# A change to a kernel

A Trainium2 kernel in raw Bass. Each change is traced through the code before it is run; then its result is given, and at the end why.

## The inputs

From the reference program:

~~~python
D_MODEL = 2048
BATCH = 1
SEQ = 256
DEPTH = 1
MEM_LEN = 256
NORM_EPS = 1e-6
DA_HEADS = 8
DA_QK_DIM = 64
DA_V_DIM = 2 * DA_QK_DIM
DA_WIDTH = DA_HEADS * DA_V_DIM
Q_BLOCK = 128
HG_HEADS = 8
HG_DK = 128
HG_DV = 128
HG_WIDTH = HG_HEADS * HG_DV
HG_CHUNK = 64
MIX_WIDTH = DA_WIDTH + HG_WIDTH
DA_Q_COLS = DA_HEADS * 2 * DA_QK_DIM
DA_K_COLS = DA_HEADS * 2 * DA_QK_DIM
DA_V_COLS = DA_WIDTH
HG_KEY_COLS = HG_HEADS * HG_DK
HG_VAL_COLS = HG_HEADS * HG_DV
IN_SIZES = (DA_Q_COLS, DA_K_COLS, DA_V_COLS, HG_KEY_COLS, HG_KEY_COLS, HG_VAL_COLS, HG_VAL_COLS)
IN_COLS = sum(IN_SIZES)
IN_SPLITS = tuple(int(v) for v in np.cumsum(IN_SIZES)[:-1])
REL_BUCKETS = 32
REL_MAX_DIST = 128
CX_HEADS = 4
CX_HEAD_DIM = 128
CX_WIDTH = CX_HEADS * CX_HEAD_DIM
FFN_HIDDEN = ((8 * D_MODEL // 3 + 255) // 256) * 256
N_MIXERS = 2
N_HEADS = 16
HEAD_DIM = 128
N_KV_GROUPS = 4
HEADS_PER_GROUP = N_HEADS // N_KV_GROUPS
CMP_BLOCK = 32
CMP_STRIDE = 16
CMP_HIDDEN = 2 * HEAD_DIM
def setup_inputs(seed=0):
    out = dict(first_inputs(seed))
    for name, value in second_inputs(seed + 1).items():
        if name != "x":
            out[name + "_2"] = value
    return out
def setup_inputs(seed=0):
    import zlib
    import numpy as np
    out = dict(_drawn_inputs(seed))
    spreads = {}
    factors = {'mix_post_g': 3.448,
     'cross_pre_g': 4.381,
     'cross_post_g': 4.263,
     'mem_norm_g': 2.83,
     'ffn_pre_g': 3.685,
     'ffn_post_g': 5.279,
     'da_subln_g': 4.14,
     'hg_onorm_g': 5.927,
     'rel_bias_2': 3.511,
     'mix_norm_g_2': 8.0,
     'ffn_norm_g_2': 6.915,
     'final_norm_g_2': 7.747,
     'cmp_pos_k_2': 8.0,
     'cmp_pos_v_2': 10.162}
    for name, (base, spread) in spreads.items():
        noise = np.random.default_rng([zlib.crc32(name.encode()), seed]).standard_normal(out[name].shape)
        drawn = base * np.exp(spread * noise) if base else spread * noise
        out[name] = __import__('jax').numpy.asarray(drawn.astype(out[name].dtype))
    for name, factor in factors.items():
        out[name] = (out[name] * factor).astype(out[name].dtype)
    return out
~~~

## The kernel

This version passes the check below. Parts that the changes do not touch are left out, as marked.

~~~python
from contextlib import ExitStack
import concourse.bass as bass
from concourse import mybir
F32 = mybir.dt.float32
F32R = mybir.dt.float32r
ALU = mybir.AluOpType
ACT = mybir.ActivationFunctionType
X = mybir.AxisListType.X
P = 128
D = 2048
T = 2
S = T * P
NB = 512
HB = 256
SLOTS = 4
UE = 1024
# ... lines 17 to 19 left out
Q_DA, K_DA, V_DA, F_HG, Q_HG, I_HG, G_HG = (1024 * n for n in range(7))
# ... lines 21 to 25 left out
CX_W = 512
# ... lines 27 to 64 left out
def build(nc, a, out):
    ctx = ExitStack()
    with ctx:
# ... lines 68 to 80 left out
        y_a = at("y_a", [P, 8, T, HB], o_al)
        junk_a = at("junk_a", [P, 2, T, NB], o_ah)
# ... lines 83 to 91 left out
        junk_r = at("junk_r", [P, 2, T, NB], o_r)
        junk_x = at("junk_x", [P, T, D], o_r + 16384)
        y_r = at("y_r", [P, 8, T, HB], o_r + 57344)
# ... lines 95 to 119 left out
        qx = at("qx", [P, T, CX_W], o); o += 4096
# ... lines 121 to 131 left out
        p2 = at("p2", [P, T, IN2], o_r)
# ... lines 133 to 207 left out
        gemms = {
            "in1f": spec(a["w_in"], 8, 2), "in1g": spec(a["w_in"], 8, 2), "in1q": spec(a["w_in"], 8, 4), "in1b": spec(a["w_in"], 8, 6),
            "ckv": spec(a["w_ckv"], 8, 2), "out1h": spec(a["w_out"], 4, 4), "out1": spec(a["w_out"], 4, 4),
            "cq": spec(a["w_cq"], 8, 1), "co": spec(a["w_co"], 2, 4),
            "ff1": spec(a["w_ffn_in"], 8, 22), "fo1": spec(a["w_ffn_out"], 22, 4),
            "in2c": spec(a["nsa_w_in_2"], 8, 2), "in2k": spec(a["nsa_w_in_2"], 8, 4), "cmp": {"units": 20, "chunks": 0},
            "in2q": spec(a["nsa_w_in_2"], 8, 1), "in2r": spec(a["nsa_w_in_2"], 8, 3),
            "out2": spec(a["nsa_w_out_2"], 8, 4),
            "ff2": spec(a["ffn_w_in_2"], 8, 22), "fo2": spec(a["ffn_w_out_2"], 22, 4),
        }
        at_unit, at_pair = 0, [0, 0]
        for name, s in gemms.items():
            s["u0"], s["pair0"] = at_unit, list(at_pair)
# ... lines 221 to 223 left out
            elif name in ("out1h", "in2r"):
# ... lines 225 to 242 left out
        def act_unit(act, cyc, j, n=UE):
            act.wait_ge(raw_full[j % SLOTS], (cyc + j // SLOTS) * 16 + 16)
            act.wait_ge(unit_used, (cyc + j // SLOTS) * SLOTS + j % SLOTS + 1)
            nc.scalar.activation(wh[:, j % SLOTS, 0:n], raw[:, j % SLOTS, 0:n], ACT.Copy).then_inc(hi_done, 1)
        def dve_unit(dve, cyc, j, n=UE):
            dve.wait_ge(hi_done, (cyc + j // SLOTS) * SLOTS + j % SLOTS + 1)
            nc.vector.tensor_tensor(wl[:, j % SLOTS, 0:n], raw[:, j % SLOTS, 0:n],
                                    wh[:, j % SLOTS, 0:n].bitcast(F32), ALU.subtract).then_inc(lo_done, 1)
# ... lines 251 to 262 left out
            ins.then_inc(unit_used, 1)
        def used(s, chunk):
            return SLOTS + s["u0"] + s["units"] * (chunk + 1)
        def cyc_of(s, i):
            return s["u0"] // SLOTS + i * (2 * s["units"] // SLOTS)
        def sp_gemm(sp, name, col=lambda c: c * NB):
            s = gemms[name]
            def body(i, chunks, first):
                for j in range(chunks * s["units"]):
# ... lines 272 to 278 stand in the diff
                for j in range(chunks * s["units"]):
                    if not (first and j < done):
                        act_unit(act, cyc_of(s, i), j)
                    if first and turn:
                        act_lead_in(act, turn, j)
                    if first and held and j == late:
                        held()
                    if first and j in also:
                        also[j]()
                    if j == late and not first:
                        evac(i, -1)
                    if j == s["units"] + late:
                        evac(i, 0)
                if first and turn:
# ... lines 293 to 298 stand in the diff
        def ahead(unit, eng, name, n=AHEAD):
            for j in range(n):
                unit(eng, gemms[name]["u0"] // SLOTS, j)
        def act_copy_out(act, name, dst, norm=None):
            s = gemms[name]
            def evac(i, c):
                chunk = 2 * i + c
                act.wait_ge(unit_used, used(s, chunk))
                if norm is None:
                    nc.scalar.activation(dst(chunk), g[:, 2 * (c % 2):2 * (c % 2) + 2, :], ACT.Copy)\
                      .then_inc(pair_free[c % 2], 1)
                    return
                act.wait_ge(rstd_done, NORM[norm] + 1)
                for t in range(T):
                    ins = nc.scalar.activation(dst(chunk)[:, t, :], g[:, 2 * (c % 2) + t, :], ACT.Copy,
                                               scale=rstd(norm)[:, t:t + 1])
                ins.then_inc(pair_free[c % 2], 1)
            return evac
        def act_squares_out(act, name, post, junk):
            s = gemms[name]
            def evac(i, c):
                chunk = 2 * i + c
                act.wait_ge(unit_used, used(s, chunk))
                for t in range(T):
                    nc.scalar.activation(junk[:, c % 2, t, :], g[:, 2 * (c % 2) + t, :], ACT.Square,
                                         accum_out=ss8[:, t, bass.ds(chunk, 1)]).then_inc(ss_done, 1)
            return evac
        def act_squares_x(act, name, junk):
            s = gemms[name]
            def evac(i, c):
                chunk = 2 * i + c
                act.wait_ge(pair_free[c % 2], s["pair0"][c % 2] + i + (2 if c >= 0 else 1))
                for t in range(T):
# ... lines 332 to 338 stand in the diff
                if first and turn:
                    dve_add_block(dve, turn, 0)
                for j in range(chunks * s["units"]):
                    if not (first and j < done):
                        dve_unit(dve, cyc_of(s, i), j)
                    if first and turn:
                        dve_lead_in(dve, turn, j)
                    if first and j in also:
                        also[j]()
                    if evac and j == late and not first:
                        evac(i, -1)
                    if evac and j == s["units"] + late:
                        evac(i, 0)
# ... lines 352 to 357 stand in the diff
            s = gemms[name]
            def evac(i, c, last=False):
                chunk = 2 * i + c
                dve.wait_ge(ss_done, SS[post] + T * chunk + T)
                if last:
                    link_d(dve, nc.vector.tensor_reduce(ss_y, ss8, X, ALU.add))
                    nc.vector.tensor_scalar(ss_y, ss_y, 1.0 / D, EPS, ALU.mult, ALU.add).then_inc(var_done, 1)
                dve.wait_ge(gb_in, 16 * gains)
                nc.vector.tensor_tensor(y[:, bass.ds(2 * chunk, 2), :, :],
                                        g[:, 2 * (c % 2):2 * (c % 2) + 2, :].rearrange("p t (b n) -> p b t n", b=2),
                                        g_b[:, bass.ds(chunk * NB, NB)].rearrange("p (b o n) -> p b o n", b=2, o=1)
                                        .broadcast_to([P, 2, T, HB]), ALU.mult).then_inc(pair_free[c % 2], 1)
                if last:
                    dve_rstd(dve, post)
                    dve.wait_ge(pair_free[0], s["pair0"][0] + s["chunks"] // 2 + 1)
                    dve.wait_ge(pair_free[1], s["pair0"][1] + s["chunks"] // 2 + 1)
            return evac
        def half_of_mixer(chunk):
            return p1[:, :, bass.ds(chunk * NB + Q_HG, NB)]
        def act_squares_y(act, name, y, junk):
            s = gemms[name]
            def evac(i, c):
                chunk = 2 * i + c
                act.wait_ge(pair_free[c % 2], s["pair0"][c % 2] + i + (2 if c >= 0 else 1))
                for t in range(T):
                    nc.scalar.activation(junk[:, c % 2, t, :].rearrange("p (b n) -> p b n", b=2),
                                         y[:, bass.ds(2 * chunk, 2), t, :], ACT.Square,
                                         accum_out=ss8[:, t, bass.ds(chunk, 1)]).then_inc(ss_done, 1)
            return evac
        def dve_halves_out(dve, name, post, y, gains):
            s = gemms[name]
            def evac(i, c, last=False):
                chunk = 2 * i + c
                yc = y[:, bass.ds(2 * chunk, 2), :, :]
                dve.wait_ge(unit_used, used(s, chunk))
                nc.vector.tensor_tensor(yc, g[:, 2 * (c % 2):2 * (c % 2) + 2, :].rearrange("p t (b n) -> p b t n", b=2),
                                        half_of_mixer(chunk).rearrange("p t (b n) -> p b t n", b=2), ALU.add)\
                  .then_inc(pair_free[c % 2], 1)
                dve.wait_ge(ss_done, SS[post] + T * chunk + T)
                if last:
                    link_d(dve, nc.vector.tensor_reduce(ss_y, ss8, X, ALU.add))
                    nc.vector.tensor_scalar(ss_y, ss_y, 1.0 / D, EPS, ALU.mult, ALU.add).then_inc(var_done, 1)
                dve.wait_ge(gb_in, 16 * gains)
                nc.vector.tensor_tensor(yc, yc, g_b[:, bass.ds(chunk * NB, NB)].rearrange("p (b o n) -> p b o n", b=2, o=1)
                                        .broadcast_to([P, 2, T, HB]), ALU.mult).then_inc(y_scaled, 1)
                if last:
                    dve_rstd(dve, post)
                    dve.wait_ge(y_scaled, 4)
            return evac
        def dve_add_out(dve, name):
            s = gemms[name]
            def evac(i, c, last=False):
                chunk = 2 * i + c
                dve.wait_ge(unit_used, used(s, chunk))
                xc = x[:, :, bass.ds(chunk * NB, NB)]
                nc.vector.tensor_tensor(xc, g[:, 2 * (c % 2):2 * (c % 2) + 2, :], xc, ALU.add).then_inc(pair_free[c % 2], 1)
            return evac
        def pe_gemm(pe, name, hi=None, lo=None, turn=None, also={}):
            s = gemms[name]
            hi, lo = (act_hi, act_lo) if hi is None else (hi, lo)
            def body(i, chunks, first):
                for j in range(chunks * s["units"]):
# ... lines 420 to 424 left out
                    if first and j in also:
                        also[j]()
                    pe_unit(pe, cyc_of(s, i), j, c, hi, lo, 2 * u, u == 0, u == s["units"] - 1)
# ... lines 428 to 431 left out
        for n, parts in (("n1", 2), ("nmem", 2), ("post1", 8), ("ncx", 2), ("postcx", 8), ("nff", 2), ("postff", 8),
                         ("n2", 2), ("nff2", 2), ("nfin", 8)):
# ... lines 434 to 437 left out
        for n, banks in (("n1", 8), ("nmem", 8), ("mixh", 4), ("mix1", 4), ("ncx", 8), ("cx", 2), ("nff", 8), ("ff1", 2 * PAIRS),
                         ("n2", 8), ("mix2", 8), ("nff2", 8), ("ff2", 2 * PAIRS)):
# ... lines 440 to 442 left out
        GAIN = {"n1": 0, "nmem": 1, "ncx": 2, "nff": 3, "n2": 4, "nff2": 5}
        ADDED = {"ncx": ("post1", 0, y_r), "nff": ("postcx", 16, y_r), "n2": ("postff", 32, y_a)}
# ... lines 445 to 449 left out
        def act_sqrt(act, name, sums=ss):
            act.wait_ge(var_done, NORM[name] + 1)
            nc.scalar.activation(rstd(name), sums, ACT.Sqrt).then_inc(sqrt_done, 1)
# ... lines 453 to 474 left out
        def act_lead_in(act, name, j):
# ... lines 476 to 478 left out
            if name in GAIN:
# ... lines 480 to 483 left out
                if j == n + 2:
                    act_sqrt(act, name)
        def act_lead_in_rest(act, name, units):
            if name in GAIN and units < TURNS[name][0] + 3:
                act_sqrt(act, name)
# ... lines 489 to 542 left out
        def after_out2(pe, b):
            c, s = b // 2, gemms["out2"]
            pe.wait_ge(pair_free[c % 2], s["pair0"][c % 2] + c // 2 + 2)
        TURNS = {
            "n1": (8, x_rows, lambda pe, b: pe.wait_ge(x_in[b // 2], 16)),
            "nmem": (8, lambda k, t: memx[:, t, k * P:(k + 1) * P], lambda pe, b: pe.wait_ge(mem_in, 16)),
            "mixh": (8, lambda k, t: mixed_rows(k, t), lambda pe, b: pe.wait_ge(mix_done, 2)),
            "mix1": (4, lambda k, t: mixed_rows(k, t), lambda pe, b: pe.wait_ge(mix_done, 4)),
            "ncx": (8, x_rows, after_add("ncx")),
            "cx": (2, lambda k, t: qx[:, t, k * P:(k + 1) * P], lambda pe, b: [pe.wait_ge(cx_kept[l], CX_H // 2 + 1) for l in LANES]),
            "nff": (8, x_rows, after_add("nff")),
            "n2": (8, x_rows, after_add("n2")),
            "mix2": (8, lambda k, t: p2[:, t, k * P:(k + 1) * P],
                     lambda pe, b: [pe.wait_ge(n_kept[l], N_H // 2 + 1) for l in LANES]),
            "nff2": (8, x_rows, after_out2),
# ... lines 558 to 569 left out
        def sp_gemm_cols(sp, name):
            s = gemms[name]
            def body(i, chunks, first):
                for j in range(16):
                    u = j % 8
                    sp_unit(sp, cyc_of(s, i), j, s["w"][:, 2 * u:2 * u + 2, bass.ds(i * NB + (j // 8) * FH, NB)])
            bodies(sp, s, body)
        def pe_ff_turn(pe, name, i):
            b0 = BANKS[name]
            pe.wait_ge(pair_free[1], gemms[name]["pair0"][1] + i + 2)
# ... lines 580 to 600 left out
        def pe_ffn_in(pe, name, turn):
            s = gemms[name]
            def body(i, chunks, first):
                for j in range(16):
                    c, u = j // 8, j % 8
                    if u == 0:
                        pe.wait_ge(pair_free[c], s["pair0"][c] + i + 1)
                    if first:
                        pe_lead_in(pe, turn, j)
                    if j == 8 and not first:
                        pe_ff_turn(pe, name, i - 1)
# ... lines 612 to 622 stand in the diff
                        if not first:
                            act_ff_turn(act, name, i - 1)
                            act.wait_ge(pair_free[1], s["pair0"][1] + i + 1)
                        act.wait_ge(unit_used, s["u0"] + SLOTS + 16 * i + 8)
                        act.wait_ge(rstd_done, NORM[turn] + 1)
                        for t in range(T):
# ... lines 629 to 636 stand in the diff
                dve.wait_ge(unit_used, s["u0"] + SLOTS + 16 * i + 16)
                for t in range(T):
                    ins = nc.vector.scalar_tensor_tensor(out=ff_h[:, t, :], in0=g[:, 2 + t, :], scalar=rstd(turn)[:, t:t + 1],
                                                         in1=ff_s[:, t, :], op0=ALU.mult, op1=ALU.mult)
                ins.then_inc(pair_free[1], 1)
            def body(i, chunks, first):
# ... lines 643 to 649 stand in the diff
                        mul(i - 1)
# ... lines 651 to 656 stand in the diff
        hg_staged, hg_turned, hg_copied, hg_diffed = sem("hg_staged"), sem("hg_turned"), sem("hg_copied"), sem("hg_diffed")
        hg_decayed, hg_weighted, hg_scored, hg_masked = sem("hg_decayed"), sem("hg_weighted"), sem("hg_scored"), sem("hg_masked")
        hg_summed, hg_far, hg_out, hg_kept = sem("hg_summed"), sem("hg_far"), sem("hg_out"), sem("hg_kept")
        f_all, g_all = p1[:, :, F_HG:F_HG + 1024], p1[:, :, G_HG:G_HG + 1024]
        def act_gates(act):
            def on_f(t, func, out=kk, src=None, done=False, **kw):
                def step():
                    ins = nc.scalar.activation(out[:, t, :], kk[:, t, :] if src is None else src[:, t, :], func, **kw)
                    ins.then_inc(hg_gates, 1) if done else link_a(act, ins)
                return step
            def first_abs():
                act.wait_ge(pair_free[1], gemms["in1f"]["pair0"][1] + 2)
# ... lines 669 to 675 left out
            def after_bulk(t):
                def step():
                    act.wait_ge(hg_bulk, t + 1)
                    on_f(t, ACT.Exp, src=f_all, done=True)()
                return step
            def silu(t):
                def step():
                    act.wait_ge(pair_free[1], gemms["in1g"]["pair0"][1] + 2)
                    nc.scalar.activation(g_all[:, t, :], g_all[:, t, :], ACT.Silu).then_inc(hg_gates, 1)
                return step
# ... lines 686 to 692 stand in the diff
                def step():
                    dve.wait_ge(hg_gates, t + 1)
                    nc.vector.scalar_tensor_tensor(out=f_all[:, t, :], in0=f_all[:, t, :], scalar=0.0, in1=kk[:, t, :],
                                                   op0=ALU.min, op1=ALU.subtract).then_inc(hg_bulk, 1)
                return step
            def one_less_f(t):
                def step():
                    dve.wait_ge(hg_gates, 3 + t)
                    nc.vector.tensor_scalar(kk[:, t, :], kk[:, t, :], -1.0, 1.0, ALU.mult, ALU.add).then_inc(hg_bulk, 1)
                return step
            def gain(t):
                def step():
                    dve.wait_ge(hg_gates, 5 + t)
                    dve.wait_ge(consts_in, CONSTS)
                    link_d(dve, nc.vector.tensor_tensor(
                        p1[:, t, G_HG:G_HG + 1024].rearrange("p (h d) -> p h d", d=HG_D),
                        p1[:, t, G_HG:G_HG + 1024].rearrange("p (h d) -> p h d", d=HG_D),
                        on_g[:, :].rearrange("p (o d) -> p o d", o=1).broadcast_to([P, HG_H, HG_D]), ALU.mult))
# ... lines 711 to 717 stand in the diff
            with pool.Fori(0, HG_H) as h:
                pool.wait_ge(hg_turned, h + 1)
                for dst, src, col in ((lf_s, p1, F_HG), (q_s, p1, Q_HG), (k_s, kk, 0)):
                    nc.gpsimd.tensor_copy(dst[:, :, :], src[:, :, bass.ds(h * HG_D + col, HG_D)]).then_inc(hg_staged, 1)
        def hg_heads(eng, head, turn):
            with eng.Fori(0, 3) as i:
                for c in range(2):
                    head(gemms["in1b"], 2 * i + c, i, c)
            for b in range(8):
                turn(eng, "nmem", b)
            for c in range(2):
                head(gemms["ckv"], 6 + c, 0, c)
        def pe_hg(pe):
# ... lines 731 to 733 left out
            def head(s, h, i, c):
                def units(first, n):
                    if first == 0:
                        pe.wait_ge(pair_free[c], s["pair0"][c] + i + 1)
                    for u in range(first, first + n):
                        pe_unit(pe, cyc_of(s, i), 8 * c + u, c, act_hi, act_lo, 2 * u, u == 0, u == 7)
# ... lines 740 to 776 left out
        def act_hg(act):
            act.sem_inc(hg_kept, 1)
            def head(s, h, i, c):
                def units(first, n):
                    for u in range(first, first + n):
                        act_unit(act, cyc_of(s, i), 8 * c + u)
# ... lines 783 to 794 left out
                mem = s is gemms["ckv"]
                dst = p1[:, :, bass.ds((2 * i + c) * NB + (KV if mem else 0), NB)]
                act_copy_out(act, "ckv" if mem else "in1b", lambda chunk: dst, "nmem" if mem else "n1")(i, c)
# ... lines 798 to 802 left out
        def dve_hg(dve):
# ... lines 804 to 809 left out
            def head(s, h, i, c):
                def units(first, n):
                    for u in range(first, first + n):
                        dve_unit(dve, cyc_of(s, i), 8 * c + u)
# ... lines 814 to 866 left out
        def dve_lambda(dve):
            dve.wait_ge(consts_in, CONSTS)
            for n in range(2):
                link_d(dve, nc.vector.tensor_tensor(lam4[:, 2 * n, :], lam4[:, 2 * n, :], lam4[:, 2 * n + 1, :], ALU.mult))
                link_d(dve, nc.vector.tensor_reduce(st[:, 70 + n:71 + n], lam4[:, 2 * n, :], X, ALU.add))
            nc.vector.tensor_scalar(sub_g[:, :], sub_g[:, :], 1.0 - LAM_INIT, None, ALU.mult).then_inc(lam_step, 1)
            dve.wait_ge(lam_step, 2)
            link_d(dve, nc.vector.tensor_tensor(neg_lam, st[:, 71:72], st[:, 70:71], ALU.subtract))
            link_d(dve, nc.vector.tensor_scalar(neg_lam, neg_lam, -LAM_INIT, None, ALU.add))
        def act_lambda(act):
            act.wait_ge(lam_step, 1)
            nc.scalar.activation(st[:, 70:72], st[:, 70:72], ACT.Exp).then_inc(lam_step, 1)
        def pool_da(pool):
            pool.wait_ge(hg_kept, HG_H + 1)
            pool.wait_ge(pair_free[1], gemms["in1b"]["pair0"][1] + 4)
# ... lines 882 to 887 left out
        oh = gemms["out1h"]
        def sp_half(sp):
            with sp.Fori(0, DA_H // 2) as i:
                for u in range(4):
                    sp_unit(sp, oh["u0"] // SLOTS + i, u, oh["w"][:, 8 + 2 * u:10 + 2 * u, bass.ds(i * NB, NB)])
        def pe_da(pe):
# ... lines 894 to 896 left out
            with pe.Fori(0, DA_H // 2) as i:
# ... lines 898 to 906 left out
                pe_unit(pe, oh["u0"] // SLOTS + i, 0, 0, act_hi, act_lo, 8, True, False)
# ... lines 908 to 916 left out
                for u in range(1, 4):
                    pe_unit(pe, oh["u0"] // SLOTS + i, u, 0, act_hi, act_lo, 8 + 2 * u, False, u == 3)
# ... lines 919 to 930 left out
        def act_da(act):
            for l in LANES:
                act.sem_inc(da_kept[l], 1)
            with act.Fori(0, DA_H // 2) as i:
# ... lines 935 to 943 left out
                for u in range(4, 7):
                    act_unit(act, oh["u0"] // SLOTS + i, u)
# ... lines 946 to 951 left out
                act_unit(act, oh["u0"] // SLOTS + i, 7)
# ... lines 953 to 957 left out
        def dve_da(dve):
# ... lines 959 to 964 left out
            with dve.Fori(0, DA_H // 2) as i:
# ... lines 966 to 992 left out
                for u in range(4, 8):
                    dve_unit(dve, oh["u0"] // SLOTS + i, u)
# ... lines 995 to 1006 left out
        def dve_mix_norm(dve, n):
# ... lines 1008 to 1016 left out
            for t in range(T):
                rows = p1[:, t, src:src + 1024].rearrange("p (h d) -> p h d", d=P)
                scale = s3[:, t, :].rearrange("p (h o) -> p h o", o=1).broadcast_to([P, 8, P])
                gain = (p1[:, t, G_HG:G_HG + 1024].rearrange("p (h d) -> p h d", d=P) if n else
                        sub_g[:, :].rearrange("p (o d) -> p o d", o=1).broadcast_to([P, 8, P]))
                link_d(dve, nc.vector.tensor_tensor(rows, rows, scale, ALU.mult))
                nc.vector.tensor_tensor(rows, rows, gain, ALU.mult).then_inc(mix_done, 1)
# ... lines 1024 to 1031 left out
        def pool_cx(pool):
            pool.wait_ge(pair_free[0], gemms["cq"]["pair0"][0] + 2)
            pool.wait_ge(pair_free[1], gemms["ckv"]["pair0"][1] + 2)
            with pool.Fori(0, CX_H // 2) as i:
                for l in LANES:
                    pool.wait_ge(cx_turned[l], i + 1)
                    nc.gpsimd.tensor_copy(cx_q[l][:, :, :], qx[:, :, bass.ds((2 * i + l) * P, P)]).then_inc(cx_staged[l], 1)
                    nc.gpsimd.tensor_copy(cx_k[l][:, :, :], p1[:, :, bass.ds((2 * i + l) * P + KV, P)])\
                      .then_inc(cx_staged[l], 1)
        def pe_cx(pe):
            pe.wait_ge(pair_free[0], gemms["cq"]["pair0"][0] + 2)
# ... lines 1043 to 1077 left out
        def act_cx(act):
            for l in LANES:
                act.sem_inc(cx_kept[l], 1)
            with act.Fori(0, CX_H // 2) as i:
# ... lines 1082 to 1094 left out
                for l in LANES:
                    act.wait_ge(cx_out[l], i + 1)
                    nc.scalar.activation(qx[:, :, bass.ds((2 * i + l) * P, P)],
# ... lines 1098 to 1116 left out
        cp = gemms["cmp"]
# ... lines 1118 to 1120 left out
        def sp_cmp(sp):
            cyc = cp["u0"] // SLOTS
            wg = gemms["in2k"]["w"]
# ... lines 1124 to 1130 left out
        def pe_blocks(pe):
# ... lines 1132 to 1136 left out
            def turn(b):
                def step():
                    pe.wait_ge(pair_free[b], gemms["in2c"]["pair0"][b] + 2)
                    if b == 1:
                        pe.wait_ge(kc_copied, 1)
                    for n in range(N_G):
                        for t in range(T):
                            ins = nc.tensor.transpose(
                                m[:, BLK_BANKS[b][n // 2], (n % 2) * S + t * P:(n % 2) * S + (t + 1) * P],
                                p2[:, t, KC + b * 512 + n * P:KC + b * 512 + (n + 1) * P], ident[:, :])
# ... lines 1147 to 1182 left out
        def pe_cmp(pe):
            pe.wait_ge(pair_free[0], cp["pair0"][0] + 1)
            for j in range(4):
                pe.wait_ge(lo_done, SLOTS + cp["u0"] + j + 1)
# ... lines 1187 to 1197 left out
            for b in range(2):
                pe.wait_ge(blk_split, 2 * b + 2)
                for j in range(8):
                    u = 4 + 8 * b + j
                    pe.wait_ge(lo_done, SLOTS + cp["u0"] + u + 1)
# ... lines 1203 to 1211 left out
        def act_cmp(act, held):
            for j in range(20):
                act_unit(act, cp["u0"] // SLOTS, j, 192 if j < 4 else UE)
                if j == 3:
                    held()
                if j == 7:
                    act.wait_ge(unit_used, SLOTS + cp["u0"] + 4)
                    for t in range(T):
                        ins = nc.scalar.activation(gate[:, t, :], g[:, t, 0:48], ACT.Sigmoid, scale=rstd("n2")[:, t:t + 1])
                    ins.then_inc(pair_free[0], 1)
        def dve_cmp(dve):
            for j in range(20):
                dve_unit(dve, cp["u0"] // SLOTS, j, 192 if j < 4 else UE)
# ... lines 1225 to 1244 left out
        def act_hidden(act):
            def square():
                act.wait_ge(unit_used, SLOTS + cp["u0"] + 20)
                nc.scalar.activation(gt, hidden, ACT.Square).then_inc(gelu_act, 1)
            def tanh():
                act.wait_ge(gelu_step, 2)
                nc.scalar.activation(gt, gt, ACT.Tanh, scale=0.7978845608028654).then_inc(gelu_act, 1)
            def copy():
                act.wait_ge(g_turned, 1)
                nc.scalar.activation(ght[:, :, :, :], m[:, 3, 0:4 * GB].rearrange("p (b k n) -> p b k n", b=2, k=2), ACT.Copy)\
                  .then_inc(g_copied, 1)
            return {3: square, 4: tanh, 6: copy}
# ... lines 1257 to 1280 left out
        nr = gemms["in2r"]
# ... lines 1282 to 1285 left out
        def n_unit(fn, eng, gi, hj, streams, first, n=1, **kw):
            if streams:
                for u in range(4 * hj + first, 4 * hj + first + n):
                    fn(eng, nr["u0"] // SLOTS + 2 * gi, u, **kw)
        def n_split(fn, eng, gi, hj, streams, first, n=1):
            if streams:
                for u in range(4 * hj + first + AHEAD, 4 * hj + first + AHEAD + n):
                    fn(eng, nr["u0"] // SLOTS + 2 * gi, u)
        def sp_queries(sp):
            with sp.Fori(0, N_G - 1) as gi:
                for u in range(8):
                    sp_unit(sp, nr["u0"] // SLOTS + 2 * gi, u, nr["w"][:, 2 * u:2 * u + 2, bass.ds(gi * NB + NB, NB)])
        def pool_n(pool):
            pool.wait_ge(pair_free[1], nr["pair0"][1] + 1)
            pool.wait_ge(cmp_out, 1)
            with pool.Fori(0, N_G) as gi:
                pool.wait_ge(ng_turned, gi + 1)
                nc.gpsimd.tensor_copy(ns_ks[:, :, :], p2[:, :, bass.ds(gi * P + KS, P)]).then_inc(ng_staged, 1)
                pool.wait_ge(pair_free[0], nr["pair0"][0] + gi + 1)
                nc.gpsimd.tensor_copy(ns_kw[:, :, :], p2[:, :, bass.ds(gi * P + KW, P)]).then_inc(ng_staged, 1)
                with pool.Fori(0, HPG // 2) as hj:
                    i = gi * 2 + hj
                    for l in LANES:
                        pool.wait_ge(n_turned[l], i + 1)
                        nc.gpsimd.tensor_copy(n_q[l][:, :, :], p2[:, :, bass.ds((2 * i + l) * P, P)]).then_inc(n_staged[l], 1)
        def pe_n(pe):
# ... lines 1312 to 1318 left out
            def group(gi, streams):
# ... lines 1320 to 1329 left out
                for hj in range(HPG // 2):
# ... lines 1331 to 1356 left out
                    for l in LANES:
                        bk, w = n_banks[l], n_w[l]
                        pe.wait_ge(n_pt[l], 3 * i + 3)
                        vs = [p2[:, t, bass.ds(gi * P + VS, P)] for t in range(T)]
                        vw = [p2[:, t, bass.ds(gi * P + VW, P)] for t in range(T)]
# ... lines 1362 to 1369 left out
        def act_n(act):
            for l in LANES:
                act.sem_inc(n_kept[l], 1)
            def group(gi, streams):
                for hj in range(HPG // 2):
# ... lines 1375 to 1382 left out
                    n_split(act_unit, act, gi, hj, streams, 0)
# ... lines 1384 to 1389 left out
                    n_split(act_unit, act, gi, hj, streams, 1, 3)
# ... lines 1391 to 1396 left out
                    if hj == 1 and streams:
                        act.wait_ge(unit_used, used(nr, gi))
                        for t in range(T):
                            ins = nc.scalar.activation(p2[:, t, bass.ds(gi * NB + NB, NB)], g[:, t, :], ACT.Copy,
                                                       scale=rstd("n2")[:, t:t + 1])
                        ins.then_inc(pair_free[0], 1)
                    for l in LANES:
                        act.wait_ge(n_out[l], i + 1)
                        nc.scalar.activation(p2[:, :, bass.ds((2 * i + l) * P, P)],
# ... lines 1406 to 1408 left out
        def dve_n(dve):
# ... lines 1410 to 1415 left out
            def group(gi, streams):
                for hj in range(HPG // 2):
                    i = gi * 2 + hj
                    n_split(dve_unit, dve, gi, hj, streams, 0)
# ... lines 1420 to 1450 left out
                    n_split(dve_unit, dve, gi, hj, streams, 1, 3)
# ... lines 1452 to 1457 left out
        def _(sp):
# ... lines 1459 to 1472 left out
            sp_gemm(sp, "in1b")
            sp_gemm(sp, "ckv")
            sp_half(sp)
            sp_gemm(sp, "out1")
            sp_gemm(sp, "cq")
            sp_gemm(sp, "co")
            sp_gemm_cols(sp, "ff1")
            sp_gemm(sp, "fo1")
            sp_gemm(sp, "in2c", lambda c: c * NB + KC)
            sp_gemm(sp, "in2k", lambda c: c * NB + KS)
            sp_cmp(sp)
            sp_gemm(sp, "in2q")
            sp_queries(sp)
            sp_gemm(sp, "out2")
            sp_gemm_cols(sp, "ff2")
            sp_gemm(sp, "fo2")
# ... lines 1489 to 1493 left out
        def _(pool):
# ... lines 1495 to 1508 left out
            pool.wait_ge(lo_evac, BANKS["nmem"] + 8)
# ... lines 1510 to 1515 left out
            pool.wait_ge(pair_free[1], gemms["co"]["pair0"][1] + 3)
            pool.dma_start(g_b[:, :], bcast(a["ffn_post_g"], D)).then_inc(gb_in, 16)
            pool.wait_ge(lo_evac, BANKS["n2"] + 8)
# ... lines 1519 to 1522 left out
            pool.wait_ge(unit_used, SLOTS + cp["u0"] + 12)
            pool.dma_start(b_n[:, :, :], dram_bias[DA_H:DA_H + N_H].rearrange("h p k -> p h k")).then_inc(bias_in, 16)
            pool_n(pool)
            pool.wait_ge(lo_evac, BANKS["ff2"] + 2 * PAIRS)
            pool.dma_start(g_a[:, :], bcast(a["final_norm_g_2"], D)).then_inc(ga_in, 16)
        @block.tensor
        def _(pe):
# ... lines 1530 to 1553 left out
            pe_gemm(pe, "out1", turn="mix1")
            pe_gemm(pe, "cq", turn="ncx")
            pe_cx(pe)
            pe_gemm(pe, "co", turn="cx")
            pe_ffn_in(pe, "ff1", "nff")
            turned_in(pe, "ff1", 2 * PAIRS)
            pe_gemm(pe, "fo1", ht_hi, ht_lo)
            pe_gemm(pe, "in2c", turn="n2")
            pe_gemm(pe, "in2k", also=pe_blocks(pe))
            pe_cmp(pe)
            pe_gemm(pe, "in2q", also=pe_hidden(pe))
            pe_n(pe)
            pe_gemm(pe, "out2", turn="mix2")
            pe_ffn_in(pe, "ff2", "nff2")
            turned_in(pe, "ff2", 2 * PAIRS)
            pe_gemm(pe, "fo2", ht_hi, ht_lo)
        def cols(dst):
            return lambda c: dst[:, :, bass.ds(c * NB, NB)]
        @block.scalar
        def _(act):
            act.sem_inc(pair_free[0], 1)
            act.sem_inc(pair_free[1], 1)
            act.wait_ge(bt_ready, 2)
            nc.scalar.activation(bt[:, :], g[0:24, 0, :], ACT.Copy).then_inc(bt_sb, 1)
            for n in range(4):
                act.wait_ge(x_in[n], 16)
            with_g, with_q = act_gates(act)
            f_out = act_copy_out(act, "in1f", lambda c: p1[:, :, bass.ds(c * NB + F_HG, NB)], "n1")
            g_out = act_copy_out(act, "in1g", lambda c: p1[:, :, bass.ds(c * NB + G_HG, NB)], "n1")
# ... lines 1583 to 1620 stand in the diff
            dve.sem_inc(lo_done, SLOTS)
            nc.vector.memset(tab[32:33, :], MASKED).then_inc(tab_ready, 1)
            dve.wait_ge(bt_ready, 2)
            nc.vector.tensor_copy(bc[:, :, :, :].rearrange("p t c h -> p (t c h)"), g[:, 1, 0:T * NC_ * N_H]).then_inc(bc_sb, 1)
            dve.wait_ge(gains_turned, 1)
            nc.vector.tensor_copy(g_cols[:, :], g[:, 2, 0:6 * 16]).then_inc(gains_ready, 1)
            dve.wait_ge(gains_ready, 1)
            with_g, with_q = dve_gates(dve)
# ... lines 1629 to 1635 stand in the diff
            for b in range(4, 8):
# ... lines 1637 to 1658 stand in the diff
            dve_rstd(dve, "nfin")
            dve.wait_ge(ga_in, 16)
            for t in range(T):
                nc.vector.scalar_tensor_tensor(out=x[:, t, :], in0=x[:, t, :], scalar=rstd("nfin")[:, t:t + 1],
                                               in1=g_a[:, :], op0=ALU.mult, op1=ALU.mult).then_inc(fin_done, 1)
_INS = ["x", "mem", "w_in", "w_out", "w_cq", "w_ckv", "w_co", "w_ffn_in", "w_ffn_out", "mix_pre_g", "mix_post_g",
        "cross_pre_g", "cross_post_g", "mem_norm_g", "ffn_pre_g", "ffn_post_g", "da_subln_g", "hg_onorm_g",
        "lambda_q1", "lambda_k1", "lambda_q2", "lambda_k2", "rel_bias", "rel_bias_2", "mix_norm_g_2", "ffn_norm_g_2",
        "final_norm_g_2", "nsa_w_in_2", "nsa_w_out_2", "cmp_pos_k_2", "cmp_w1_k_2", "cmp_w2_k_2", "cmp_pos_v_2",
# ... lines 1668 to 1689 left out
~~~

## The check

Each version is built for the chip and then run in the instruction-level simulator with its race detector on. The run must end, and the outputs must be finite and agree with the reference within bounds. A version can fail by a data race, a semaphore race, a deadlock, NaN or inf, wrong values, a read of memory that it has not written, or a refusal by the build. The simulator fills memory that was never written with NaN and refuses most reads of bytes that still belong to an earlier tile.

## Change 1, to the kernel above

~~~diff
--- before.py
+++ after.py
@@ -272,7 +272,7 @@
                     c, u = 2 * i + j // s["units"], j % s["units"]
                     sp_unit(sp, cyc_of(s, i), j, s["w"][:, 2 * u:2 * u + 2, bass.ds(col(c), NB)])
             bodies(sp, s, body)
-        def act_gemm(act, name, evac, turn=None, held=None, hold=False, also={}, done=0):
+        def act_gemm(act, name, evac, turn=None, held=None, hold=False, also={}, done=0, then=None):
             s = gemms[name]
             late = min(3, s["units"] - 1)
             def body(i, chunks, first):
@@ -293,6 +293,8 @@
                     act_lead_in_rest(act, turn, chunks * s["units"])
             bodies(act, s, body)
             n = s["chunks"]
+            if then:
+                ahead(act_unit, act, then)
             if not hold:
                 evac(*((n // 2, -1) if n > 1 else (0, 0)))
         AHEAD = 3
@@ -332,7 +334,7 @@
                     nc.scalar.activation(junk[:, c % 2, t, :], x[:, t, bass.ds(chunk * NB, NB)], ACT.Square,
                                          accum_out=ss8[:, t, bass.ds(chunk, 1)]).then_inc(ss_done, 1)
             return evac
-        def dve_gemm(dve, name, evac=None, turn=None, also={}, done=0):
+        def dve_gemm(dve, name, evac=None, turn=None, also={}, done=0, then=None):
             s = gemms[name]
             late = min(3, s["units"] - 1)
             def body(i, chunks, first):
@@ -352,6 +354,8 @@
                 if first and turn:
                     dve_lead_in_rest(dve, turn, chunks * s["units"])
             bodies(dve, s, body)
+            if then:
+                ahead(dve_unit, dve, then)
             if evac:
                 evac(s["chunks"] // 2, -1, True)
         def dve_scale_out(dve, name, post, y, gains):
@@ -612,11 +616,12 @@
                     pe_unit(pe, cyc_of(s, i), j, c, act_hi, act_lo, 2 * u, u == 0, u == 7)
             bodies(pe, s, body)
             pe_ff_turn(pe, name, PAIRS - 1)
-        def act_ffn_in(act, name, turn):
+        def act_ffn_in(act, name, turn, then):
             s = gemms[name]
             def body(i, chunks, first):
                 for j in range(16):
-                    act_unit(act, cyc_of(s, i), j)
+                    if not first or j >= AHEAD:
+                        act_unit(act, cyc_of(s, i), j)
                     if first:
                         act_lead_in(act, turn, j)
                     if j == 11:
@@ -629,8 +634,9 @@
                             ins = nc.scalar.activation(ff_s[:, t, :], g[:, t, :], ACT.Silu, scale=rstd(turn)[:, t:t + 1])
                         ins.then_inc(pair_free[0], 1)
             bodies(act, s, body)
+            ahead(act_unit, act, then)
             act_ff_turn(act, name, PAIRS - 1)
-        def dve_ffn_in(dve, name, turn):
+        def dve_ffn_in(dve, name, turn, then):
             s = gemms[name]
             def mul(i):
                 dve.wait_ge(pair_free[0], s["pair0"][0] + i + 2)
@@ -643,7 +649,8 @@
                 if first:
                     dve_add_block(dve, turn, 0)
                 for j in range(16):
-                    dve_unit(dve, cyc_of(s, i), j)
+                    if not first or j >= AHEAD:
+                        dve_unit(dve, cyc_of(s, i), j)
                     if first:
                         dve_lead_in(dve, turn, j)
                     if j == 3 and not first:
@@ -651,6 +658,7 @@
                     if j == 11 and not first:
                         dve_ff_turn(dve, name, i - 1)
             bodies(dve, s, body)
+            ahead(dve_unit, dve, then)
             mul(PAIRS - 1)
             dve_ff_turn(dve, name, PAIRS - 1)
         hg_gates, hg_bulk = sem("hg_gates"), sem("hg_bulk")
@@ -686,7 +694,8 @@
             with_g = {4: first_abs, 5: on_f(1, ACT.Abs, src=f_all), 6: on_f(0, ACT.Exp, scale=-1.0),
                       7: on_f(1, ACT.Exp, scale=-1.0), 8: on_f(0, ACT.Ln, bias=1.0, done=True),
                       9: on_f(1, ACT.Ln, bias=1.0, done=True), 12: mem_squares_first, 13: mem_squares(1, junk_m1)}
-            with_q = {1: lambda: act_sqrt(act, "nmem"), 4: after_bulk(0), 5: after_bulk(1), 6: silu(0), 7: silu(1)}
+            with_q = {1: lambda: act_sqrt(act, "nmem"), 4: after_bulk(0), 5: after_bulk(1), 6: silu(0), 7: silu(1),
+                      9: lambda: act_lambda(act)}
             return with_g, with_q
         def dve_gates(dve):
             def log_f(t):
@@ -711,7 +720,7 @@
                 return step
             with_g = {10: log_f(0), 11: log_f(1)}
             with_q = {0: lambda: dve_var(dve, "nmem"), 2: lambda: dve_rstd(dve, "nmem"), 5: one_less_f(0),
-                      6: one_less_f(1), 7: gain(0), 8: gain(1)}
+                      6: one_less_f(1), 7: gain(0), 8: gain(1), 10: lambda: dve_lambda(dve)}
             return with_g, with_q
         def pool_hg(pool):
             pool.wait_ge(hg_bulk, 4)
@@ -1583,38 +1592,36 @@
             act_gemm(act, "in1f", f_out, "n1", hold=True)
             act_gemm(act, "in1g", g_out, held=lambda: f_out(1, -1), hold=True, also=with_g)
             act_gemm(act, "in1q", act_copy_out(act, "in1q", lambda c: p1[:, :, bass.ds(c * NB + Q_HG, NB)], "n1"),
-                     held=lambda: g_out(1, -1), also=with_q)
-            act_lambda(act)
+                     held=lambda: g_out(1, -1), also=with_q, then="in1b")
             act.wait_ge(bt_stored, 16)
-            ahead(act_unit, act, "in1b", SLOTS)
+            act_unit(act, gemms["in1b"]["u0"] // SLOTS, AHEAD)
             act_hg(act)
             act_mix_norm(act, 1)
             for b in range(4, 8):
                 act_turn_bank(act, "mixh", b)
             act_da(act)
             act_mix_norm(act, 0)
-            act_gemm(act, "out1", act_squares_y(act, "out1", y_r, junk_r), "mix1", done=SLOTS)
+            act_gemm(act, "out1", act_squares_y(act, "out1", y_r, junk_r), "mix1", done=SLOTS, then="cq")
             act_sqrt(act, "post1", ss_y)
-            act_gemm(act, "cq", act_copy_out(act, "cq", cols(qx), "ncx"), "ncx")
-            ahead(act_unit, act, "co", SLOTS)
+            act_gemm(act, "cq", act_copy_out(act, "cq", cols(qx), "ncx"), "ncx", done=AHEAD, then="co")
+            act_unit(act, gemms["co"]["u0"] // SLOTS, AHEAD)
             act_cx(act)
-            act_gemm(act, "co", act_squares_out(act, "co", "postcx", junk_r), "cx", done=SLOTS)
+            act_gemm(act, "co", act_squares_out(act, "co", "postcx", junk_r), "cx", done=SLOTS, then="ff1")
             act_sqrt(act, "postcx", ss_y)
-            act_ffn_in(act, "ff1", "nff")
-            act_gemm(act, "fo1", act_squares_out(act, "fo1", "postff", junk_a))
+            act_ffn_in(act, "ff1", "nff", "fo1")
+            act_gemm(act, "fo1", act_squares_out(act, "fo1", "postff", junk_a), done=AHEAD, then="in2c")
             act_sqrt(act, "postff", ss_y)
             c_out = act_copy_out(act, "in2c", lambda c: p2[:, :, bass.ds(c * NB + KC, NB)], "n2")
             k_out = act_copy_out(act, "in2k", lambda c: p2[:, :, bass.ds(c * NB + KS, NB)], "n2")
-            act_gemm(act, "in2c", c_out, "n2", hold=True)
+            act_gemm(act, "in2c", c_out, "n2", hold=True, done=AHEAD)
             act_gemm(act, "in2k", k_out, held=lambda: c_out(1, -1), hold=True, also=act_blocks(act))
             act_cmp(act, lambda: k_out(2, -1))
-            act_gemm(act, "in2q", act_copy_out(act, "in2q", cols(p2), "n2"), also=act_hidden(act))
+            act_gemm(act, "in2q", act_copy_out(act, "in2q", cols(p2), "n2"), also=act_hidden(act), then="in2r")
             act_compressed(act)
-            ahead(act_unit, act, "in2r")
             act_n(act)
-            act_gemm(act, "out2", lambda i, c: None, "mix2", done=AHEAD)
-            act_ffn_in(act, "ff2", "nff2")
-            act_gemm(act, "fo2", act_squares_x(act, "fo2", junk_a))
+            act_gemm(act, "out2", lambda i, c: None, "mix2", done=AHEAD, then="ff2")
+            act_ffn_in(act, "ff2", "nff2", "fo2")
+            act_gemm(act, "fo2", act_squares_x(act, "fo2", junk_a), done=AHEAD)
             act_sqrt(act, "nfin", ss_y)
         @block.vector
         def _(dve):
@@ -1629,7 +1636,6 @@
             dve_gemm(dve, "in1f", turn="n1")
             dve_gemm(dve, "in1g", also=with_g)
             dve_gemm(dve, "in1q", also=with_q)
-            dve_lambda(dve)
             ahead(dve_unit, dve, "in1b", SLOTS)
             dve_hg(dve)
             dve_mix_norm(dve, 1)
@@ -1637,22 +1643,23 @@
                 dve_turn_bank(dve, "mixh", b)
             dve_da(dve)
             dve_mix_norm(dve, 0)
-            dve_gemm(dve, "out1", dve_halves_out(dve, "out1", "post1", y_r, 1), "mix1", done=SLOTS)
-            dve_gemm(dve, "cq", turn="ncx")
+            dve_gemm(dve, "out1", dve_halves_out(dve, "out1", "post1", y_r, 1), "mix1", done=SLOTS,
+                     then="cq")
+            dve_gemm(dve, "cq", turn="ncx", done=AHEAD)
             ahead(dve_unit, dve, "co", SLOTS)
             dve_cx(dve)
-            dve_gemm(dve, "co", dve_scale_out(dve, "co", "postcx", y_r, 2), "cx", done=SLOTS)
-            dve_ffn_in(dve, "ff1", "nff")
-            dve_gemm(dve, "fo1", dve_scale_out(dve, "fo1", "postff", y_a, 3))
-            dve_gemm(dve, "in2c", turn="n2")
+            dve_gemm(dve, "co", dve_scale_out(dve, "co", "postcx", y_r, 2), "cx", done=SLOTS, then="ff1")
+            dve_ffn_in(dve, "ff1", "nff", "fo1")
+            dve_gemm(dve, "fo1", dve_scale_out(dve, "fo1", "postff", y_a, 3), done=AHEAD, then="in2c")
+            dve_gemm(dve, "in2c", turn="n2", done=AHEAD)
             dve_gemm(dve, "in2k", also=dve_blocks(dve))
             dve_cmp(dve)
             dve_gemm(dve, "in2q", also=dve_hidden(dve))
             ahead(dve_unit, dve, "in2r")
             dve_n(dve)
-            dve_gemm(dve, "out2", dve_add_out(dve, "out2"), "mix2", done=AHEAD)
-            dve_ffn_in(dve, "ff2", "nff2")
-            dve_gemm(dve, "fo2", dve_add_out(dve, "fo2"))
+            dve_gemm(dve, "out2", dve_add_out(dve, "out2"), "mix2", done=AHEAD, then="ff2")
+            dve_ffn_in(dve, "ff2", "nff2", "fo2")
+            dve_gemm(dve, "fo2", dve_add_out(dve, "fo2"), done=AHEAD)
             dve.wait_ge(ss_done, SS["nfin"] + 8)
             link_d(dve, nc.vector.tensor_reduce(ss_y, ss8, X, ALU.add))
             nc.vector.tensor_scalar(ss_y, ss_y, 1.0 / D, EPS, ALU.mult, ALU.add).then_inc(var_done, 1)
~~~

### Trace

1. The hunks in order.
- `act_gemm` and `dve_gemm` gain `then=`: `ahead(...)` issues three units (`AHEAD = 3`) of the next gemm before the final `evac`. Touches `raw`, `wh`, `wl`, `raw_full`, `unit_used`, `hi_done`, `lo_done`.
- `act_ffn_in` and `dve_ffn_in` gain `then`, skip their first three units on the first body, and run `ahead` before the closing silu/multiply/turn work.
- `act_gates`: `with_q` gains `9: lambda: act_lambda(act)`. Touches `st[:, 70:72]`, `lam_step`.
- `dve_gates`: `with_q` gains `10: lambda: dve_lambda(dve)`. Touches `lam4`, `st`, `sub_g`, `neg_lam`, `lam_step`.
- The scalar program drops the standalone `act_lambda`, replaces some `ahead` calls with `then=` plus a fourth `act_unit`, and passes `done=AHEAD`.
- The vector program drops the standalone `dve_lambda` and makes matching `then`/`done` edits.

2. `then=` before the final `evac`: can the three early units wait on something that only that `evac` supplies? `act_unit` waits `unit_used` at global unit index + 1. `used` is `SLOTS + ...`, so the count starts at 4. Unit u0+2 of the next gemm therefore needs the tensor engine to have used units through u0−2, the second-last unit of the current gemm. Take `in1q` with four chunks: its last chunk, 3, uses pair 1, whose previous holder, chunk 1, was evacuated inside the loop at `evac(i, -1)` with j == late in the second body. The last chunk's matmuls therefore do not need the final `evac(2, -1)`. The final `evac` waits `used(s, chunk)`, which arrives from those same matmuls. No cycle comes from this placement.

3. Count matching of the two engines over the weight units. `in1q` to `in1b`: scalar does three by `then="in1b"`, then `act_unit(act, ..., AHEAD)`, which is j = 3. Vector keeps `ahead(..., "in1b", SLOTS)`, which is j = 0 to 3. Four each, in the same order. `cq`: both issue three via `out1` and both pass `done=AHEAD`. `co`: scalar 3 + 1, vector 4, both `done=SLOTS`. `ff1`, `fo1`, `in2c`, `ff2` and `fo2`: three ahead on both engines, and three skipped on both (`if not first or j >= AHEAD` or `done=AHEAD`). `in2r`: scalar by `then`, vector by its old `ahead`. No unit is issued twice or missed.

4. Does the scalar `then` for `in2r` before its last `in2q` evacuation starve vector? Vector reaches `ahead(dve_unit, dve, "in2r")` after its own `in2q` units and waits only on `hi_done`, which scalar now raises earlier. That direction is harmless.

5. The ff sections: `ahead(dve_unit, dve, then)` sits before `mul(PAIRS - 1)`, and scalar's `ahead` before `act_ff_turn`. The early units of `fo1` need `unit_used` through the second-last `ff1` unit. The last pair's matmuls for c = 1 need `pair_free[1]` from `mul(PAIRS - 2)`, issued inside the last body at the printed `mul(i - 1)`. They also need `pe_ff_turn(pe, name, i - 1)` at j == 8, whose evacuations are in the loop at j == 11. Scalar's unit j = 11 requires `unit_used` only through unit 7 of the same body, so the tensor engine can be standing at j = 8 while scalar reaches j = 11. That closes on the printed waits; the inside of `act_ff_turn` is left out.

6. The lambda handshake. `dve_lambda` ends its products with `.then_inc(lam_step, 1)` on the `sub_g` instruction, then runs `dve.wait_ge(lam_step, 2)`. `act_lambda` begins with `act.wait_ge(lam_step, 1)` and its Exp increments `lam_step` to 2. So scalar cannot leave `act_lambda` until vector has entered `dve_lambda` and passed the `sub_g` instruction. In the previous version both calls stood after all of `in1q`'s units, with nothing between them on vector that needed a later scalar unit.

7. Where do the two now stand? Scalar's body runs, per j, `act_unit(act, cyc_of(s, i), j)`, then `also[j]()`. Vector's body runs `dve_unit(dve, cyc_of(s, i), j)`, then `also[j]()`. `in1q` has `done=0` on both and eight units per chunk, so the first body covers j = 0 to 15 and includes both keys.

8. Numbers. `in1f` and `in1g` have two chunks of eight units each, so by the printed cycle formula `in1q` starts at unit 32 and `cyc` is 8 in the first body. Scalar at j = 9 issues unit 41 and `hi_done` reaches 42. It then enters `also[9]` and stops at `lam_step >= 1`. Vector at j = 9 waits `hi_done >= (8 + 2) * 4 + 1 + 1 = 42` and passes. At j = 10 it first runs `dve_unit`, which waits `hi_done >= (8 + 2) * 4 + 2 + 1 = 43`. Only after that would `also[10]` call `dve_lambda`.

9. Who can raise `hi_done` to 43? The printed incrementer is the activation in `act_unit`, and the next one on the scalar queue is unit 42 at j = 10, behind the blocked `act_lambda`. Could the scalar queue overtake that wait? The Trainium skill's PSUM page states that ScalarE and VectorE queues are strict FIFO, and the wait precedes the unit in that engine's own stream. Could `lam_step` already be 1? Its printed increments are the `sub_g` instruction and the Exp. A starting value of 1 would let vector's wait for 2 be met before the Exp, so the protocol presumes zero. A starting offset on `hi_done` would likewise let vector read `wh` before scalar wrote it.

10. Compare the neighbouring entries to test whether the key convention could be the reverse. `dve_var` for `nmem` sits at vector key 0 and its consumer `act_sqrt` at scalar key 1: vector's j = 0 needs only scalar unit 0, already issued. `after_bulk` at scalar keys 4 and 5 consumes vector work from the earlier `in1g` gemm. `one_less_f(0)` at vector key 5 consumes scalar key 4. So scalar waiting on vector needs a strictly smaller vector key. The new pair has scalar 9 waiting on vector 10, the wrong way round.

11. Does the tensor engine or SP break the tie? The tensor engine takes units after `lo_done` and stalls once vector's splits stop. SP refills raw slots and increments neither `lam_step` nor `hi_done`. The pool engine does not appear in the lambda exchange.

12. Weighing: steps 2 to 5 close on the unit counts and the printed waits. The lambda entries form a cycle: scalar at j = 9 waits for vector's `lam_step`, and vector at j = 10 waits for scalar's unit 10. It does not depend on timing and is reached in the first body of `in1q`, ahead of most of the reordered places. The forecast is that the version hangs there.

Verdict before the run: it deadlocks (chance of passing: 3 in 100).

### Result

The version deadlocked.

~~~text
DeadlockException: Deadlock detected!
simulate(): machine quiescent with 49 timeline(s) still parked — deadlock:
  core 0 I-10017: parked on SemWait { wait: SyncWait { sync_type: semaphore, id: 179, ant_name: Some("lam_step"), wait_mode: sem_ge_imm, wait_value: Some(1), wait_reg: None }, receive_overhead_ns: 8 }
  core 0 I-12653: parked on SemWait { wait: SyncWait { sync_type: semaphore, id: 104, ant_name: Some("hi_done"), wait_mode: sem_ge_imm, wait_value: Some(43), wait_reg: None }, receive_overhead_ns: 7 }
  core 0 I-15013: parked on SemWait { wait: SyncWait { sync_type: semaphore, id: 146, ant_name: Some("hg_turned"), wait_mode: sem_ge_reg, wait_value: None, wait_reg: Some("Pool_tmp_1659") }, receive_overhead_ns: 8 }
[cut]
~~~

## Trying a fix

Steps 7 to 9 found this: `lam_step` at 1 is scalar's wait under key 9, and `hi_done` at 43 is vector's wait before key 10. The cut message's `hg_turned` wait is likely downstream. Vector key 9 suffices, because scalar issues unit 9 before `also[9]`.

~~~diff
--- before.py
+++ after.py
@@ -721,5 +721,5 @@
             with_g = {10: log_f(0), 11: log_f(1)}
             with_q = {0: lambda: dve_var(dve, "nmem"), 2: lambda: dve_rstd(dve, "nmem"), 5: one_less_f(0),
-                      6: one_less_f(1), 7: gain(0), 8: gain(1), 10: lambda: dve_lambda(dve)}
+                      6: one_less_f(1), 7: gain(0), 8: gain(1), 9: lambda: dve_lambda(dve)}
             return with_g, with_q
         def pool_hg(pool):
~~~

Vector at key 9 needs only `hi_done` 42, raised before scalar enters `act_lambda`. Scalar then gets `lam_step` 1 and its Exp supplies 2 without needing vector's later units. Key 9 was free on vector. The first hang may have hidden a fault in the early units, which were never reached; their printed counts and waits close, but several helpers are left out, so passing is likely rather than certain. Chance of passing: 85 in 100.

The patched version passed the check.

The pass confirms that key 9 on both engines completes the lambda handshake, and the check found no second fault; the patched version was not run on a chip. The patch cures the cycle, keeps every part of the change, and adds no wait. It gives up only one slot of placement: vector's unit 10 now stands behind `dve_lambda`. The `then` and `done` edits passed together, none tested alone. The try's remark on `hg_turned` rests on left-out lines.

## Why change 1 failed

A wait must not precede, on its own engine, work that its signaller needs before it signals. Here each engine's printed order is unit j, then `also[j]()`. Before the change both lambda calls stood after all `in1q` units, so no unit of that gemm was queued behind either wait. A chip would hang too: the Trainium skill's "Debugging Trainium Hangs" lists unsatisfiable waits as a cause, and step 9 gives the queue order.

The trace in hindsight. The forecast was right. Step 8 decided it, its 42 and 43 recount correctly, and step 9 closed the cycle.

Step 10 is false in "needs a strictly smaller vector key". An equal key works too, as the patched version shows with key 9 on both: scalar's unit 9 comes before its lambda wait, and vector's unit 9 needs no more of `hi_done`. The pair failed because 10 exceeds 9.

Step 1 is false in listing the silu among the closing work that `ahead` precedes: the last silu stands at j == 11 inside the last body, and `ahead` is called after `bodies`.

Step 5 admitted that `act_ff_turn` is unprinted. Steps 7 and 11 also lean on left-out lines, `bodies` and `pe_unit`. The patched version keeps the `then` and `done` edits, so the doubts of steps 2 to 5 about cycles and unit counts are settled for the check.

To carry over. When a handshake between two engines is moved, write both streams in order and check that the signaller's waits before its signal need, directly or through another engine, nothing that the waiting engine issues after its wait.
